# A change to a kernel

A Trainium2 kernel in Tile. Each change is traced through the code before it is run; then its result is given, and at the end why.

## The inputs

From the reference program:

~~~python
D_MODEL = 1024
BATCH = 1
SEQ = 512
DEPTH = 2
MIX_WIDTH = 2 * D_MODEL
N_GROUPS = 4
GROUP_WIDTH = MIX_WIDTH // N_GROUPS
N_IN_SPLITS = 10
IN_WIDTH = N_IN_SPLITS * GROUP_WIDTH
EPS = 1e-6
S5_CH = 16
S5_GROUPS = GROUP_WIDTH // S5_CH
S5_STATE = 64
S5_DT_MIN = 1e-3
S5_DT_MAX = 1e-1
DA_HEADS = 4
DA_HEAD_DIM = GROUP_WIDTH // DA_HEADS // 2
DA_V_DIM = 2 * DA_HEAD_DIM
ROPE_THETA = 500000.0
ROPE_DIMS = DA_HEAD_DIM // 4
Q_BLOCK = 128
LRU_BLOCKS = 8
LRU_BLOCK_DIM = GROUP_WIDTH // LRU_BLOCKS
LRU_C = 8.0
CONV_WIDTH = 4
MEM_TOKENS = 256
MEM_HEADS = 4
MEM_HEAD_DIM = GROUP_WIDTH // MEM_HEADS
kernel_name = "hymba_s5_diffattn_rglru_memory"
F32 = jnp.float32
~~~

The reference program's inputs, by name, type and shape:

~~~text
x: float32 [1, 512, 1024]
mem: float32 [1, 256, 1024]
positions: int32 [1, 512]
norm_g: float32 [2, 1024]
w_in: float32 [2, 1024, 5120]
w_out: float32 [2, 2048, 1024]
s5_lambda_re: float32 [2, 32, 64]
s5_lambda_im: float32 [2, 32, 64]
s5_log_dt: float32 [2, 32]
s5_b_re: float32 [2, 32, 64, 16]
s5_b_im: float32 [2, 32, 64, 16]
s5_c_re: float32 [2, 32, 16, 64]
s5_c_im: float32 [2, 32, 16, 64]
s5_d: float32 [2, 32, 16]
s5_w_glu: float32 [2, 512, 1024]
da_lambda_q1: float32 [2, 64]
da_lambda_k1: float32 [2, 64]
da_lambda_q2: float32 [2, 64]
da_lambda_k2: float32 [2, 64]
da_subln_g: float32 [2, 128]
lru_conv_w: float32 [2, 4, 512]
lru_conv_b: float32 [2, 512]
lru_w_a: float32 [2, 8, 64, 64]
lru_b_a: float32 [2, 512]
lru_w_x: float32 [2, 8, 64, 64]
lru_b_x: float32 [2, 512]
lru_lambda: float32 [2, 512]
mem_norm_g: float32 [2, 1024]
w_mem_kv: float32 [2, 1024, 1024]
final_norm_g: float32 [1024]
~~~

## The kernel

This version passes the check below. Parts that the changes do not touch are left out, as marked.

~~~python
import math
from contextlib import ExitStack
import numpy as np
import concourse.bass as bass
import concourse.tile as tile
from concourse import mybir
from concourse._compat import with_exitstack
F32 = mybir.dt.float32
F32R = mybir.dt.float32r
BF16 = mybir.dt.bfloat16
I32 = mybir.dt.int32
AF = mybir.ActivationFunctionType
ALU = mybir.AluOpType
AX = mybir.AxisListType
P = 128
D = 1024
L = 512
NT = L // P
DEPTH = 2
GW = 512
EPS = 1e-6
MEMT = 256
T = 4
NC = L // T
ROPE_THETA = 500000.0
ORDER = ["q v k kv cx au cg bg mq ag mg gl oAM0 oAM1 oBC0 oBC1".split(),
         "q k cx v kv au mq bg mg ag cg gl oAM0 oAM1 oBC0 oBC1".split()]
C_ID, C_DM, C_IF, C_KEEP, C_CM, C_END = 0, 128, 144, 152, 152, 280
def shape_constants():
    c = np.zeros((P, C_END), np.float32)
    c[:, C_ID:C_ID + 128] = np.eye(P)
    dm = np.zeros((2, T, 16, 16), np.float32)
    dm[:, 0] = np.eye(16)
    c[:, C_DM:C_DM + 16] = dm.reshape(P, 16)
    q, k = np.arange(P)[:, None], np.arange(P)[None, :]
    c[:, C_CM:C_CM + 128] = np.where(k > q, np.float32(-1e30), np.float32(0))
    c[:, C_IF:C_IF + 8] = (np.float32(ROPE_THETA)
                           ** (-np.arange(0, 16, 2, dtype=np.float32) / np.float32(16)))[None]
    return c
MEM_AHEAD = 2
BD_AHEAD = 3
S5P_AT = 2
D_MEM = (3, 2, 1)
D_S5 = (1, 1, 2, 2, 1, 2)
D_AT = 2
class Streams:
    def __init__(self):
        self.now = 0
        self.hook = lambda: None
        self.live = {}
    def start(self, name, gen):
        self.live[name] = [gen, self.now]
    def step(self, name):
        s = self.live[name]
        try:
            d = next(s[0])
            s[1] = self.now + (1 if d is None else d)
        except StopIteration:
            del self.live[name]
    def tick(self):
        self.now += 1
        self.hook()
        for name in list(self.live):
            if name in self.live and self.live[name][1] <= self.now:
                self.step(name)
    def join(self, *names):
        while any(n in self.live for n in names):
            self.tick()
@with_exitstack
def tile_kernel(ctx: ExitStack, tc: tile.TileContext, A, out):
    nc = tc.nc
    V, S, G, PE = nc.vector, nc.scalar, nc.gpsimd, nc.tensor
    const = ctx.enter_context(tc.tile_pool(name="const", bufs=1))
    wpool = ctx.enter_context(tc.tile_pool(name="wpool", bufs=2))
    big = ctx.enter_context(tc.tile_pool(name="big", bufs=14))
    mid = ctx.enter_context(tc.tile_pool(name="mid", bufs=4))
    sm2 = ctx.enter_context(tc.tile_pool(name="sm2", bufs=10))
    tiny = ctx.enter_context(tc.tile_pool(name="tiny", bufs=2))
    ps = ctx.enter_context(tc.tile_pool(name="ps", bufs=1, space=bass.MemoryType.PSUM))
    uid = [0]
    def nm(s):
        uid[0] += 1
        return f"{s}_{uid[0]}"
    def b8(shape, name, dtype=F32):
        return big.tile(shape, dtype, tag="b8", name=nm(name))
    def b4(shape, name, dtype=F32):
        return mid.tile(shape, dtype, tag="b4", name=nm(name))
    def b2(shape, name, dtype=F32):
        return sm2.tile(shape, dtype, tag="b2", name=nm(name))
    def ti(n, name):
        return tiny.tile([P, n], F32, tag=name, name=nm(name))
    def acc(shape=(P, 512)):
        return ps.tile(list(shape), F32, tag="acc", bufs=4, name=nm("acc"))
    def sc2(shape):
        return ps.tile(list(shape), F32, tag="sc", bufs=1, name=nm("sc"))
    def tp(shape=(P, 4, 128)):
        return ps.tile(list(shape), F32, tag="tp", bufs=2, name=nm("tp"))
    def ms(shape):
        return ps.tile(list(shape), F32, tag="tp", bufs=2, name=nm("ms"))
# ... lines 100 to 104 left out
    NRAW, NHI, NLO = 2, 3, 3
    def w_dma(upto):
        while loaded[0] < min(upto, len(pieces)):
            w_load(loaded[0])
            loaded[0] += 1
    def w_load(i):
        src = pieces[i]
        raw = wpool.tile([P, 1024], F32, tag="raw", bufs=NRAW, name=nm("raw"))
        if len(src.shape) == 3:
            nc.sync.dma_start(out=raw.rearrange("p (a b) -> p a b", a=src.shape[1]), in_=src)
        else:
            dst = raw.rearrange("p (a b c) -> p a b c", a=src.shape[1], b=src.shape[2])
            for j in range(src.shape[2]):
                nc.sync.dma_start(out=dst[:, :, j], in_=src[:, :, j])
        wbuf[i] = raw
    def w_split(i, pool_):
        while split[pool_] < min(i + 1, len(pieces)):
            j = split[pool_]
            split[pool_] += 1
            if pool_ == "hi":
                hi = wpool.tile([P, 1024], F32R, tag="whi", bufs=NHI, name=nm("whi"))
                S.copy(hi, wbuf[j])
                wbuf[j] = (wbuf[j], hi)
            else:
                w_split(j, "hi")
                raw, hi = wbuf[j]
                lo = wpool.tile([P, 1024], F32R, tag="wlo", bufs=NLO, name=nm("wlo"))
# ... lines 132 to 134 left out
    def w_use(i):
        w_split(i + NHI - 1, "hi")
        w_split(i + NLO - 1, "lo")
        return wbuf.pop(i)
    xr = A["x"].rearrange("o (t p) d -> p (o t) d", p=P)
    xd = ctx.enter_context(tc.tile_pool(name="xd", bufs=1, space=bass.MemoryType.DRAM)).tile([L, D], F32, tag="xd", name="xd")
    xdr = xd.rearrange("(t p) d -> p t d", p=P)
    xt = {}
    def new_x():
        xt[0] = b8([P, 2, D], "x")
        xt[1] = b8([P, 2, D], "x")
    def xs(t):
        return xt[t // 2][:, t % 2, :]
    new_x()
    cst = const.tile([P, C_KEEP], F32, tag="cst", name="cst")
# ... lines 150 to 152 left out
    def kview(w):
        return w.rearrange("(k p) c -> p k c", p=P)
    w_in, w_out = A["w_in"], A["w_out"]
    plan = []
    COL = {n: i * GW for i, n in enumerate(["au", "ag", "q", "k", "v", "bg", "cx", "cg", "mq", "mg"])}
    def add(l, n, u, ps_):
        plan.append((l, n, u, list(range(len(pieces), len(pieces) + len(ps_)))))
        pieces.extend(ps_)
    def cm_pieces(w, c0):
        v = kview(w[:, c0:c0 + 256])
        return [v[:, 0:4], v[:, 4:8]]
    def tm_pieces(w, c0):
        v = kview(w[:, c0:c0 + 512])
        return [v[:, 2 * i:2 * i + 2] for i in range(v.shape[1] // 2)]
    for l in range(DEPTH):
        for n in ORDER[l]:
            if n == "kv":
                for u in range(2):
                    add(l, "mk", u, cm_pieces(A["w_mem_kv"][l], 256 * u))
                add(l, "mv", 0, tm_pieces(A["w_mem_kv"][l], 512))
            elif n == "gl":
                w = A["s5_w_glu"][l].rearrange("(k p) (s c) -> p k s c", p=P, s=2)
                for u in range(2):
                    add(l, "gl", u, [w[:, 2 * i:2 * i + 2, :, 256 * u:256 * u + 256] for i in range(2)])
            elif n[0] == "o":
                ps_ = []
                for g in n[1:3]:
                    r0 = 512 * "ABCM".index(g)
                    ps_ += tm_pieces(w_out[l, r0:r0 + 512], 512 * int(n[3]))
                add(l, "o", n[1:], ps_)
            elif n in ("q", "k", "v", "au"):
                add(l, n, 0, tm_pieces(w_in[l], COL[n]))
            else:
                for u in range(2):
                    add(l, n, u, cm_pieces(w_in[l], COL[n] + 256 * u))
    eps_t = const.tile([P, 1], F32, tag="eps", name="eps")
    V.memset(eps_t, EPS)
    sq0 = ti(1, "sq0")
    S.activation(sq0, eps_t, AF.Sqrt)
    posi = const.tile([P, NT], I32, tag="posi", name="posi")
    nc.sync.dma_start(out=xs(0), in_=xr[:, 0, :])
    S.dma_start(out=grow, in_=A["norm_g"][0:1, :])
    ident = cst[:, C_ID:C_ID + 128]
    nc.sync.dma_start(out=cst[:, C_ID:C_KEEP], in_=A["consts"][:, C_ID:C_KEEP])
    for t in range(1, NT):
# ... lines 198 to 200 left out
    for half in range(2):
        PE.matmul(gnp[:, half], one, grow[:, 512 * half:512 * half + 512], start=True, stop=True)
    gnb = gnp.rearrange("p a b -> p (a b)")
    nc.sync.dma_start(out=posi, in_=A["positions"].rearrange("o (t p) -> p (o t)", p=P))
# ... lines 205 to 220 left out
    for i, n in enumerate(["da_lambda_q1", "da_lambda_k1", "da_lambda_q2", "da_lambda_k2"]):
        nc.sync.dma_start(out=dal[:, i], in_=A[n].partition_broadcast(P))
    def rstd_of(src, width, junk):
        ss = ti(1, "ss")
        S.activation(junk, src, AF.Square, accum_out=ss)
        sd = ti(1, "sd")
        S.activation(sd, ss, AF.Sqrt, scale=1.0 / width, bias=eps_t)
        r = ti(1, "rstd")
        V.reciprocal(r, sd)
        return r
    def norm_h(t):
        h = b4([P, D], "h")
        r = rstd_of(xs(t), D, h)
        scale_h(h, t, r)
        return h
    def scale_h(h, t, r):
        for half in range(2):
            c = slice(512 * half, 512 * half + 512)
            V.scalar_tensor_tensor(out=h[:, c], in0=xs(t)[:, c], scalar=r, in1=cur["gnb"][:, c], op0=ALU.mult, op1=ALU.mult)
    lastins = {}
    def transpose_split(h, hi, lo, c0):
        for half in range(2):
            pt = tp()
            for k in range(4):
                kk = half * 4 + k
                lastins["pe"] = PE.transpose(pt[:, k, :], h[:, kk * 128:(kk + 1) * 128], ident)
            dh = hi[half][:, :, c0:c0 + 128]
            lastins["act"] = S.copy(dh, pt)
            lastins["dve"] = V.tensor_tensor(out=lo[half][:, :, c0:c0 + 128], in0=pt, in1=dh, op=ALU.subtract)
    cur = {"gnb": gnb}
    def new_hT():
        cur["hi"] = [b8([P, 4, L], "hThi", F32R), b8([P, 4, L], "hThi", F32R)]
        cur["lo"] = [b8([P, 4, L], "hTlo", F32R), b8([P, 4, L], "hTlo", F32R)]
# ... lines 254 to 266 left out
    pv = const.tile([P, DEPTH, 81], F32, tag="pv", name="pv")
    S.copy(pv, pvp)
    lre, lim = pv[:, :, 0:16], pv[:, :, 16:32]
    def c32(name, n=16):
        return const.tile([P, DEPTH, n], F32, tag=name, name=name)
    def tt(o, a, b, op):
        V.tensor_tensor(out=o, in0=a, in1=b, op=op)
# ... lines 274 to 279 left out
    dsum = const.tile([P, 2, DEPTH], F32, tag="dsum", name="dsum")
# ... lines 281 to 288 left out
    S.activation(e4, e4, AF.Exp, scale=-1.0)
    ang = b2([P, 64], "ang")
    posf = const.tile([P, NT], F32, tag="posf", name="posf")
# ... lines 292 to 296 left out
    MAGIC = 12582912.0
# ... lines 298 to 311 left out
    sn = const.tile([P, 64], F32, tag="sn", name="sn")
    cs = const.tile([P, 64], F32, tag="cs", name="cs")
    S.activation(sn, ang, AF.Sin)
    S.activation(cs, ang, AF.Sin, scale=0.5)
# ... lines 316 to 321 left out
    apr = const.tile([P, DEPTH, 16, 5], F32, tag="apr", name="apr")
    api = const.tile([P, DEPTH, 16, 5], F32, tag="api", name="api")
# ... lines 324 to 327 left out
    apr2 = const.tile([P, 32, 4], F32, tag="apr2", name="apr2")
    api2 = const.tile([P, 32, 4], F32, tag="api2", name="api2")
    nlam = const.tile([P, DEPTH], F32, tag="nlam", name="nlam")
    sbg = const.tile([P, DEPTH], F32, tag="sbg", name="sbg")
    hb = c32("hb", 8)
    def params():
# ... lines 334 to 337 left out
        def cmul(o, a, b):
            tt(tA, apr[:, :, :, a], apr[:, :, :, b], ALU.mult)
            tt(tB, api[:, :, :, a], api[:, :, :, b], ALU.mult)
            tt(apr[:, :, :, o], tA, tB, ALU.subtract)
            tt(tA, apr[:, :, :, a], api[:, :, :, b], ALU.mult)
            tt(tB, api[:, :, :, a], apr[:, :, :, b], ALU.mult)
            tt(api[:, :, :, o], tA, tB, ALU.add)
# ... lines 345 to 352 left out
        def dbl(co, so, ci, si):
            tt(tA, si, si, ALU.mult)
            V.scalar_tensor_tensor(out=tB, in0=si, scalar=2.0, in1=ci, op0=ALU.mult, op1=ALU.mult)
            V.tensor_scalar(out=co, in0=tA, scalar1=-2.0, scalar2=1.0, op0=ALU.mult, op1=ALU.add)
            V.tensor_copy(so, tB)
# ... lines 358 to 364 left out
        V.reciprocal(rden, rden)
        V.tensor_scalar(out=nr, in0=apr[:, :, :, 1], scalar1=1.0, scalar2=None, op0=ALU.subtract)
        tt(tA, nr, lre, ALU.mult)
        tt(tB, ni, lim, ALU.mult)
# ... lines 369 to 371 left out
        tt(tB, nr, lim, ALU.mult)
        tt(tA, tA, tB, ALU.subtract)
        tt(f_im, tA, rden, ALU.mult)
        yield
        yield
        tt(nlam, dsum[:, 1, :], dsum[:, 0, :], ALU.subtract)
        LAM_INIT = [0.8 - 0.6 * math.exp(-0.3 * l) for l in range(DEPTH)]
        for l in range(DEPTH):
            V.tensor_scalar(out=nlam[:, l:l + 1], in0=nlam[:, l:l + 1], scalar1=-LAM_INIT[l], scalar2=None, op0=ALU.add)
        for l in range(DEPTH):
            V.tensor_scalar(out=sbg[:, l:l + 1], in0=pv[:, l, 32:33], scalar1=0.5 * (1.0 - LAM_INIT[l]), scalar2=None, op0=ALU.mult)
        V.tensor_scalar(out=z4, in0=e4, scalar1=2.0, scalar2=None, op0=ALU.add)
        V.reciprocal(z4, z4)
        tt(z4, z4, e4, ALU.mult)
        tt(zz, z4, z4, ALU.mult)
        V.tensor_scalar(out=pl, in0=zz, scalar1=2.0 / 17, scalar2=2.0 / 15, op0=ALU.mult, op1=ALU.add)
        for n in (13, 11, 9, 7, 5, 3, 1):
            if n in (11, 5):
                yield
            tt(pl, pl, zz, ALU.mult)
            V.tensor_scalar(out=pl, in0=pl, scalar1=2.0 / n, scalar2=None, op0=ALU.add)
        tt(pl, pl, z4, ALU.mult)
        V.tensor_scalar(out=cpos, in0=llam, scalar1=-1.0, scalar2=0.0, op0=ALU.mult, op1=ALU.max)
        tt(cpos, cpos, pl, ALU.add)
        V.tensor_scalar(out=hb, in0=pv[:, :, 53:61], scalar1=0.5, scalar2=None, op0=ALU.mult)
        V.tensor_scalar(out=cneg, in0=cpos, scalar1=-4.0, scalar2=None, op0=ALU.mult)
        V.tensor_scalar(out=cpos, in0=cpos, scalar1=4.0, scalar2=None, op0=ALU.mult)
    idb = const.tile([P, P], BF16, tag="idb", name="idb")
    cmb = const.tile([P, P], BF16, tag="cmb", name="cmb")
    V.tensor_copy(idb, ident)
    V.tensor_copy(cmb, cmk)
    nsum = const.tile([P, NT], F32, tag="nsum", name="nsum")
    mrs = const.tile([P, 2], F32, tag="mrs", name="mrs")
    WT = [const.tile([P, 4, 2, 64], F32, tag=f"WT{i}", name=f"WT{i}") for i in range(2)]
    VV = [const.tile([P, 4, 2, T, 16], F32, tag=f"VV{i}", name=f"VV{i}") for i in range(2)]
    MT = const.tile([P, 2, T, 4, 16], F32, tag="MT", name="MT")
    for t_ in WT + VV + [MT]:
        G.memset(t_, 0.0)
    late.close()
    def cm_block(rhs, nk, evac, ids, ncol=L):
        hi, lo = rhs
        a = [acc(), acc()]
        nh = nk // 2
        for hf, pid in enumerate(ids):
            whi, wlo = (w.rearrange("p (k c) -> p k c", k=nh) for w in w_use(pid))
            for j in range(2):
                c = slice(j * 128, (j + 1) * 128)
                i = 0
                for kk in range(nh):
                    k = hf * nh + kk
                    for w, h in ((whi, hi), (whi, lo), (wlo, hi)):
                        PE.matmul(a[j][:, :ncol], w[:, kk, c], h(k), start=(hf == 0 and i == 0),
                                  stop=(hf == 1 and i == 3 * nh - 1))
                        i += 1
                if hf == 1:
                    evac(j, a[j])
                yield
    def tm_block(lhs, evac, ids, tiles=NT, late=False):
        hi, lo = lhs
        a = [acc() for _ in range(tiles)]
        np_ = len(ids)
        wv = {}
        def mm(p, t):
            whi, wlo = wv[p]
            for kk in range(2):
                k = 2 * p + kk
                for i, (h, w) in enumerate(((hi, whi), (hi, wlo), (lo, whi))):
                    PE.matmul(a[t], h(k, t), w[:, kk, :], start=(p == 0 and kk == 0 and i == 0),
                              stop=(p == np_ - 1 and kk == 1 and i == 2))
            if p == np_ - 1:
                evac(t, a[t])
        def take(p):
            wv[p] = [w.rearrange("p (k c) -> p k c", k=2) for w in w_use(ids[p])]
        for p in range(np_ - 2 if late else np_):
            take(p)
            for t in range(tiles):
                mm(p, t)
                if t % 2 == 1:
                    yield
        if late:
            take(np_ - 2)
            take(np_ - 1)
            for t in range(tiles):
                mm(np_ - 2, t)
                mm(np_ - 1, t)
                yield
    def h_cm():
        hi, lo = cur["hi"], cur["lo"]
        return (lambda k: hi[k // 4][:, k % 4, :]), (lambda k: lo[k // 4][:, k % 4, :])
    def h_tm():
        hi, lo = cur["hi"], cur["lo"]
        return ((lambda k, t: hi[k // 4][:, k % 4, t * 128:(t + 1) * 128]),
                (lambda k, t: lo[k // 4][:, k % 4, t * 128:(t + 1) * 128]))
    def h_au():
        hi = [a.rearrange("p k (c s) -> p k s c", s=T) for a in cur["hi"]]
        lo = [a.rearrange("p k (c s) -> p k s c", s=T) for a in cur["lo"]]
        return ((lambda k, t: hi[k // 4][:, k % 4, t, :]), (lambda k, t: lo[k // 4][:, k % 4, t, :]))
    def qk_evac(dst):
        def f(t, a):
            z = b2([P, 8, 64], "qz")
            S.copy(z, a.rearrange("p (m d) -> p m d", d=64))
            z12 = z[:, :, 0:16].rearrange("p m (s f) -> p m s f", f=8)
            ca = rcos[:, t, :].unsqueeze(1).unsqueeze(1).to_broadcast([P, 8, 2, 8])
            sa = rsin[:, t, :].unsqueeze(1).unsqueeze(1).to_broadcast([P, 8, 2, 8])
            rab = b2([P, 2, 8, 2, 8], "rab")
            ra, rb = rab[:, 0], rab[:, 1]
            tt(ra, z12, ca, ALU.mult)
            tt(rb, z12, sa, ALU.mult)
            tt(z12[:, :, 0, :], ra[:, :, 0, :], rb[:, :, 1, :], ALU.subtract)
            tt(z12[:, :, 1, :], ra[:, :, 1, :], rb[:, :, 0, :], ALU.add)
            pend.append((dst, t, z, st.now))
        return f
    pend = []
    def flush_qk():
        while pend and st.now - pend[0][3] >= 2:
            dst, t, z, _ = pend.pop(0)
            pt = tp()
            for j in range(4):
                PE.transpose(pt[:, j, :], z[:, 2 * j:2 * j + 2, :].rearrange("p m d -> p (m d)"), ident)
            ts = slice(t * 128, (t + 1) * 128)
            if len(dst) == 1:
                S.copy(dst[0][:, :, ts], pt)
            else:
                for m in range(2):
                    own, oth = slice(m * 64, m * 64 + 64), slice(64 - m * 64, 128 - m * 64)
                    S.copy(dst[m][own, :, ts], pt[own])
                    tt(dst[m][oth, :, ts], pt[own], dst[m][own, :, ts], ALU.subtract)
    st.hook = flush_qk
    def attention(l, R):
# ... lines 501 to 505 left out
        oss = const.tile([P, 16], F32, tag="oss", name=nm("oss"))
# ... lines 507 to 509 left out
        live = {}
        qs_ = {}
        def q_parts(i):
            qi = qT[:, :, i * 128:(i + 1) * 128]
            qh = b4([P, 2, 4, 128], "qh", F32R)
            ql = b4([P, 2, 4, 128], "ql", F32R)
            for m in range(2):
                own, oth = slice(m * 64, m * 64 + 64), slice(64 - m * 64, 128 - m * 64)
                S.copy(qh[own, m], qi[own])
                S.copy(qh[oth, m], qi[own])
                tt(ql[own, m], qi[own], qh[own, m], ALU.subtract)
                tt(ql[oth, m], qi[own], qh[own, m], ALU.subtract)
            qs_[i] = (qh, ql)
        def scores(n):
            i, h = items[n]
            N = (i + 1) * 128
            M = max(N, 256)
# ... lines 527 to 550 left out
        def ptrans(n):
            i, h = items[n]
            e, rc, _ = live[n]
            pt = tp()
            for j in range(i + 1):
                PE.transpose(pt[:, j, :], e[:, 0, j * 128:(j + 1) * 128], ident)
            pT = b2([P, 4, 128], "pT")
            S.copy(pT[:, :i + 1, :], pt[:, :i + 1, :])
            live[n] = (None, rc, pT)
        def av(n):
            i, h = items[n]
            _, rc, pT = live.pop(n)
            a = ms((P, 128))
            for j in range(i + 1):
                PE.matmul(a, pT[:, j, :], v[:, j, h * 128:(h + 1) * 128], start=(j == 0), stop=(j == i))
            S.activation(o[:, h, i * 128:(i + 1) * 128], a, AF.Copy, scale=rc[:, 0:1])
            jk = b2([P, 128], "jk")
            S.activation(jk, a, AF.Square, scale=rc[:, 0:1], accum_out=oss[:, i * 4 + h:i * 4 + h + 1])
# ... lines 569 to 576 left out
    def attention_fin(l, R):
        o, oss, gate = R["o"], R["oss"], R["bg"]
        sd = const.tile([P, 16], F32, tag="osd", name=nm("osd"))
        S.activation(sd, oss, AF.Sqrt, scale=1.0 / 128, bias=eps_t)
        rs = const.tile([P, 16], F32, tag="ors", name=nm("ors"))
# ... lines 582 to 592 left out
    def gate_evac(g, u):
        def f(j, a):
            th = b2([P, L], "th")
            S.activation(th, a, AF.Tanh, scale=0.5)
            V.scalar_tensor_tensor(out=g[:, 2 * u + j, :], in0=th, scalar=1.0, in1=a, op0=ALU.add, op1=ALU.mult)
        return f
    def lru(l, R):
        while "par" in st.live:
            yield
        bd = R["bd"]
        xc = R["xc"]
        r_ = b8([P, 4, L], "lr")
        i_ = b8([P, 4, L], "li")
        for c in range(4):
            xh = b2([P, L], "xh", F32R)
            xl = b2([P, L], "xl", F32R)
            S.copy(xh, xc[:, c, :])
            tt(xl, xc[:, c, :], xh, ALU.subtract)
            for w, dst in enumerate((r_, i_)):
                p_ = tp((P, L))
                bh, bl = bd[w]
                PE.matmul(p_, bh[:, c, :], xh, start=True, stop=False)
                PE.matmul(p_, bh[:, c, :], xl, start=False, stop=False)
                PE.matmul(p_, bl[:, c, :], xh, start=False, stop=True)
                S.activation(dst[:, c, :], p_, AF.Tanh, scale=0.5, bias=hb[:, l, 4 * w + c:4 * w + c + 1])
            yield
        for c in range(4):
            V.scalar_tensor_tensor(out=xc[:, c, :], in0=i_[:, c, :], scalar=1.0, in1=xc[:, c, :], op0=ALU.add, op1=ALU.mult)
            S.activation(i_[:, c, :], r_[:, c, :], AF.Tanh, scale=cpos[:, l, c:c + 1], bias=cpos[:, l, c:c + 1])
        yield
        for c in range(4):
            S.activation(r_[:, c, :], r_[:, c, :], AF.Exp, scale=cneg[:, l, c:c + 1], bias=cneg[:, l, c:c + 1])
            a2 = b2([P, L], "a2")
            S.activation(a2, r_[:, c, :], AF.Square)
            V.scalar_tensor_tensor(out=i_[:, c, :], in0=a2, scalar=1.0, in1=i_[:, c, :], op0=ALU.add, op1=ALU.mult)
            yield
        S.activation(i_.rearrange("p c t -> p (c t)"), i_.rearrange("p c t -> p (c t)"), AF.Sqrt)
        yield
        for c in range(4):
            tt(xc[:, c, :], xc[:, c, :], i_[:, c, :], ALU.mult)
            V.tensor_tensor_scan(out=i_[:, c, :], data0=r_[:, c, :], data1=xc[:, c, :], initial=0.0, op0=ALU.mult, op1=ALU.add)
            yield
        R["yc"] = i_
    def gated(y, g, scale, c):
        V.scalar_tensor_tensor(out=g[:, c, :], in0=y[:, c, :], scalar=scale, in1=g[:, c, :], op0=ALU.mult, op1=ALU.mult)
    def mem_prep(l, R):
        mt = [b4([P, D], "mt"), b4([P, D], "mt")]
        for t in range(2):
            nc.sync.dma_start(out=mt[t], in_=A["mem"].rearrange("o (t p) d -> p (o t) d", p=P)[:, t, :])
        mg = b4([P, D], "mg")
        S.dma_start(out=mg, in_=A["mem_norm_g"][l, :].partition_broadcast(P))
        R["mt"], R["mgb"] = mt, mg
    def mem_norm(l, R):
# ... lines 646 to 661 left out
        R["mhi"], R["mlo"] = mhi, mlo
    def split_evac(hi, lo, a):
        S.copy(hi, a)
        tt(lo, a, hi, ALU.subtract)
    def mem_attention(l, R):
# ... lines 667 to 671 left out
        for h in range(4):
            s = sc2((P, NT, MEMT))
            for t in range(NT):
                ts = slice(t * 128, (t + 1) * 128)
                for i, (q, k) in enumerate(((qmh, kmh), (qmh, kml), (qml, kmh))):
                    PE.matmul(s[:, t, :], q[:, h, ts], k[:, h, :], start=(i == 0), stop=(i == 2))
            mx = ti(4, "mmx")
            V.tensor_reduce(out=mx, in_=s, op=ALU.max, axis=AX.X)
            nmx = ti(4, "mnx")
            V.tensor_scalar(out=nmx, in0=mx, scalar1=-scale, scalar2=None, op0=ALU.mult)
            e = b4([P, NT, MEMT], "me")
            sm = ti(4, "msm")
            for t in range(NT):
                S.activation(e[:, t, :], s[:, t, :], AF.Exp, bias=nmx[:, t:t + 1], scale=scale, accum_out=sm[:, t:t + 1])
            rc = ti(4, "mrc")
            V.reciprocal(rc, sm)
            for t in range(NT):
                S.activation(e[:, t, :], e[:, t, :], AF.Copy, scale=rc[:, t:t + 1])
            yield D_MEM[0]
            pT = b8([P, 2, 2, L], "mpT", F32R)
            for mb in range(2):
                pt = tp()
                for t in range(NT):
                    PE.transpose(pt[:, t, :], e[:, t, mb * 128:(mb + 1) * 128], ident)
                split_evac(pT[:, 0, mb], pT[:, 1, mb], pt.rearrange("p t q -> p (t q)"))
            yield D_MEM[1]
            y = tp((P, L))
            i = 0
            for mb in range(2):
                for v_, j in ((vmh, 0), (vmh, 1), (vml, 0)):
                    PE.matmul(y, v_[:, mb, h * 128:(h + 1) * 128], pT[:, j, mb, :], start=(i == 0), stop=(i == 5))
                    i += 1
            V.scalar_tensor_tensor(out=gate[:, h, :], in0=y, scalar=0.5, in1=gate[:, h, :], op0=ALU.mult, op1=ALU.mult)
            yield D_MEM[2]
    def s5_load(l, R):
        B = [b2([P, 32, 16], "B") for _ in range(2)]
        Cw = b2([P, 4, 2, 64], "Cw")
        for i, n in enumerate(("s5_b_re", "s5_b_im")):
            src = A[n][l].rearrange("g p h -> p g h")
            nc.sync.dma_start(out=B[0][i * 64:(i + 1) * 64], in_=src)
            nc.sync.dma_start(out=B[1][64 - i * 64:128 - i * 64], in_=src)
        for i, n in enumerate(("s5_c_re", "s5_c_im")):
            nc.sync.dma_start(out=Cw[:, :, i], in_=A[n][l].rearrange("(b g) h p -> (g h) b p", b=4))
        R["B"], R["Cw"] = B, Cw
    bbx = const.tile([P, 32, 16], F32, tag="bbx", name="bbx")
    cs_ = const.tile([P, 32, 16], F32, tag="cs_", name="cs_")
    cc_ = const.tile([P, 2, 16, 16], F32, tag="cc_", name="cc_")
    tab0 = const.tile([P, 2, 16, 16], F32, tag="tab0", name="tab0")
    tab1 = const.tile([P, 2, 16, 8], F32, tag="tab1", name="tab1")
    def bc(ap, axis, shape):
        return ap.unsqueeze(axis).to_broadcast(shape)
    def s5_params(l, R):
        while "par" in st.live:
            yield
        B, Cw = R["B"], R["Cw"]
        f2 = b2([P, 2, 32], "f2")
        f2_re, f2_im = f2[:, 0], f2[:, 1]
        for dst, src in ((apr2, apr), (api2, api), (f2_re, f_re), (f2_im, f_im)):
            for half in range(2):
                for g in range(2):
                    oh, ih = slice(half * 64, (half + 1) * 64), slice(g * 64, (g + 1) * 64)
                    if len(src.shape) == 4:
                        S.copy(dst[oh].rearrange("p (q g) d -> p q g d", g=2)[:, :, g], src[ih, l, :, 0:4])
                    else:
                        S.copy(dst[oh].rearrange("p (q g) -> p q g", g=2)[:, :, g], src[ih, l])
            yield
        t1 = b2([P, 32, 16], "t1")
        t2 = b2([P, 32, 16], "t2")
        fr = bc(f2_re, 2, [P, 32, 16])
        fi = bc(f2_im, 2, [P, 32, 16])
        V.tensor_scalar(out=B[1][0:64], in0=B[1][0:64], scalar1=-1.0, scalar2=None, op0=ALU.mult)
        tt(t1, B[0], fr, ALU.mult)
        tt(t2, B[1], fi, ALU.mult)
        yield
        tt(bbx, t1, t2, ALU.add)
        yield
        pc = tp((P, 4, 128))
        for b in range(4):
            PE.transpose(pc[:, b], Cw[:, b].rearrange("p i c -> p (i c)"), ident)
        for i in range(2):
            hs = slice(i * 64, (i + 1) * 64)
            S.activation(cs_[hs].rearrange("p (b g) h -> p b (g h)", b=4), pc[hs], AF.Copy, scale=1.0 if i == 0 else -1.0)
        for i in range(2):
            for g in range(2):
                S.copy(cc_[g * 64:(g + 1) * 64, i], cs_[i * 64:(i + 1) * 64].rearrange("p (q g) h -> p q g h", g=2)[:, :, g])
        yield
        cn, sn_ = ph_c[:, l, :], ph_s[:, l, :]
        for tab, size in ((tab0, 16), (tab1, 8)):
# ... lines 760 to 762 left out
            while n < size:
                cb, sb = bc(cn, 2, [P, 16, n]), bc(sn_, 2, [P, 16, n])
                u1, u2 = t1[:, 0:16, :n], t2[:, 0:16, :n]
                tt(u1, tab[:, 0, :, 0:n], cb, ALU.mult)
                tt(u2, tab[:, 1, :, 0:n], sb, ALU.mult)
                tt(tab[:, 0, :, n:2 * n], u1, u2, ALU.subtract)
                tt(u1, tab[:, 1, :, 0:n], cb, ALU.mult)
                tt(u2, tab[:, 0, :, 0:n], sb, ALU.mult)
                tt(tab[:, 1, :, n:2 * n], u1, u2, ALU.add)
                n *= 2
                c2, s2, q2 = ti(16, "cn"), ti(16, "sn"), ti(16, "q2")
                tt(q2, sn_, sn_, ALU.mult)
                V.scalar_tensor_tensor(out=s2, in0=sn_, scalar=2.0, in1=cn, op0=ALU.mult, op1=ALU.mult)
                V.tensor_scalar(out=c2, in0=q2, scalar1=-2.0, scalar2=1.0, op0=ALU.mult, op1=ALU.add)
                cn, sn_ = c2, s2
                yield
    def au_evac(au):
        def f(s, a):
            S.copy(au[:, :, :, T - 1 - s, :].rearrange("p q g h -> p (q g) h"), a.rearrange("p (a h) -> p a h", h=16))
        return f
    def s5(l, R):
        au = R["au"]
        U = b8([P, 16, NC], "U")
        for f in range(4):
            pt = tp()
            for j in range(4):
                q = 4 * f + j
                PE.transpose(pt[:, j, :], au[:, q].rearrange("p g r h -> p (g r h)"), ident)
            S.copy(U[:, 4 * f:4 * f + 4, :], pt)
            yield
        yg = b8([P, T, 16, 2, 16], "yg")
        xp = [b2([P, 4, NC], f"xp{i}") for i in range(2)]
        for i in range(2):
            V.memset(xp[i][:, :, 0], 0.0)
        def w_rows(f):
            sh = [P, 8, T, 16]
            gs8 = slice(8 * f, 8 * f + 8)
            t1 = b2(sh, "wt1")
            t2 = b2(sh, "wt2")
            tt(t1, bc(apr2[:, gs8], 3, sh), bc(bbx[:, gs8], 2, sh), ALU.mult)
            bby = tiny.tile([P, 8, 16], F32, tag="bby", bufs=1, name=nm("bby"))
            for i in range(2):
                hs, ot = slice(i * 64, i * 64 + 64), slice(64 - i * 64, 128 - i * 64)
                S.activation(bby[hs], bbx[ot, gs8], AF.Copy, scale=-1.0 if i == 0 else 1.0)
            tt(t2, bc(api2[:, gs8], 3, sh), bc(bby, 2, sh), ALU.mult)
            tt(t1, t1, t2, ALU.add)
            return t1.rearrange("p (q g) d h -> p q (g d h)", g=2)
        def w_turn(f, wd):
            pt = tp()
            for j in range(4):
                PE.transpose(pt[:, j, :], wd[:, j], ident)
            pk = ms((P, 4, 2, 16))
            for j in range(4):
                PE.matmul(pk[:, j].rearrange("p g h -> p (g h)"), wd[:, j],
                          cs_[:, 8 * f + 2 * j:8 * f + 2 * j + 2, :].rearrange("p g h -> p (g h)"), start=True, stop=True)
            for i in range(2):
                for g in range(2):
                    hs = slice(g * 64, (g + 1) * 64)
                    S.copy(WT[i][hs, :, g, :], pt[hs, :, i * 64:(i + 1) * 64])
            kq = tiny.tile([P, 4, 16], F32, tag="kq", bufs=1, name=nm("kq"))
            tt(kq, bc(pv[:, l, 65 + 4 * f:69 + 4 * f], 2, [P, 4, 16]), bc(cst[:, C_DM:C_DM + 16], 1, [P, 4, 16]), ALU.mult)
            for g in range(2):
                hs = slice(g * 64, (g + 1) * 64)
                tt(kq[hs], pk[hs, :, g], kq[hs], ALU.add)
            return kq
        def kernel_rows(kq):
            for t in range(T):
                n = 16 * (t + 1)
                for g in range(2):
                    G.dma_start(out=MT[g * 64 + 64 - n:g * 64 + 64, g, t], in_=kq[g * 64:g * 64 + n])
        def c_weights(f):
            qs = slice(4 * f, 4 * f + 4)
            sh = [P, 4, T, 16]
            t1 = b2(sh, "wt1")
            t2 = b2(sh, "wt2")
            a_r = bc(apr[:, l, qs, 1:5], 3, sh)
            a_i = bc(api[:, l, qs, 1:5], 3, sh)
            c_r = bc(cc_[:, 0, qs], 2, sh)
            c_i = bc(cc_[:, 1, qs], 2, sh)
            for dst, x1, x2, op in ((VV[0], a_r, a_i, ALU.add), (VV[1], a_i, a_r, ALU.subtract)):
                tt(t1, x1, c_r, ALU.mult)
                tt(t2, x2, c_i, ALU.mult)
                for g in range(2):
                    hs = slice(g * 64, (g + 1) * 64)
                    tt(dst[hs, :, g], t1[hs], t2[hs], op)
        def states(f):
            B = sc2((P, 2, 4, NC))
            for j in range(4):
                for i in range(2):
                    PE.matmul(B[:, i, j, :], WT[i][:, j].rearrange("p g c -> p (g c)"), U[:, 4 * f + j, :], start=True, stop=True)
            return B
        def outputs(f):
            y = tp()
            for j in range(4):
                PE.matmul(y[:, j, :], U[:, 4 * f + j, :], MT[:, :, :, j, :], start=True, stop=False)
                for i in range(2):
                    PE.matmul(y[:, j, :], xp[i][:, j, :], VV[i][:, j].rearrange("p g t h -> p (g t h)"),
                              start=False, stop=(i == 1))
            S.copy(yg[:, :, 4 * f:4 * f + 4].rearrange("p t q g h -> p t (q g) h"),
                   y.rearrange("p q (g t h) -> p t (q g) h", g=2, t=T))
        def turned(f, B):
            qs = slice(4 * f, 4 * f + 4)
            u = b2([P, 4, NC], "u")
            tcq = b2([P, 4, NC], "tcq")
            tsq = b2([P, 4, NC], "tsq")
            s4 = [P, 4, 8, 16]
            v4 = [a.rearrange("p q (a b) -> p q a b", b=16) for a in (u, tcq, tsq)]
            f0 = [bc(tab0[:, i, qs], 2, s4) for i in range(2)]
            f1 = [bc(tab1[:, i, qs], 3, s4) for i in range(2)]
            tt(v4[1], f0[0], f1[0], ALU.mult)
            tt(v4[0], f0[1], f1[1], ALU.mult)
            tt(tcq, tcq, u, ALU.subtract)
            tt(v4[2], f0[1], f1[0], ALU.mult)
            tt(v4[0], f0[0], f1[1], ALU.mult)
            tt(tsq, tsq, u, ALU.add)
            xr_ = [b2([P, 4, NC], f"xr{i}") for i in range(2)]
            tt(xr_[0], B[:, 0], tcq, ALU.mult)
            tt(u, B[:, 1], tsq, ALU.mult)
            tt(xr_[0], xr_[0], u, ALU.add)
            tt(xr_[1], B[:, 1], tcq, ALU.mult)
            tt(u, B[:, 0], tsq, ALU.mult)
            tt(xr_[1], xr_[1], u, ALU.subtract)
            return xr_, u, tcq, tsq
        def scans(f, xr_):
            for j in range(4):
                dec = mag4[:, l, 4 * f + j:4 * f + j + 1].to_broadcast([P, NC])
                for i in range(2):
                    V.tensor_tensor_scan(out=xr_[i][:, j, :], data0=dec, data1=xr_[i][:, j, :], initial=0.0,
                                         op0=ALU.mult, op1=ALU.add)
        def turned_back(xr_, u, tcq, tsq):
            m = NC - 1
            tcm, tsm, v = tcq[:, :, :m], tsq[:, :, :m], u[:, :, :m]
            xm = [a[:, :, :m] for a in xr_]
            xo = [a[:, :, 1:] for a in xp]
            tt(xo[0], xm[0], tcm, ALU.mult)
            tt(v, xm[1], tsm, ALU.mult)
            tt(xo[0], xo[0], v, ALU.subtract)
            tt(xo[1], xm[0], tsm, ALU.mult)
            tt(v, xm[1], tcm, ALU.mult)
            V.scalar_tensor_tensor(out=xo[1], in0=xo[1], scalar=-1.0, in1=v, op0=ALU.mult, op1=ALU.subtract)
        wd = w_rows(0)
        yield D_S5[0]
        kq = w_turn(0, wd)
        yield D_S5[1]
        for f in range(4):
            B = states(f)
            if f:
                outputs(f - 1)
            kernel_rows(kq)
            x_ = turned(f, B)
            yield D_S5[2]
            scans(f, x_[0])
            if f < 3:
                wd = w_rows(f + 1)
                turned_back(*x_)
                yield D_S5[3]
                c_weights(f)
            else:
                c_weights(f)
                turned_back(*x_)
                yield D_S5[3]
            yield D_S5[4]
            if f < 3:
                kq = w_turn(f + 1, wd)
                yield D_S5[5]
        outputs(3)
        yield
        yhi = b8([P, 4, L], "yhi", F32R)
        ylo = b8([P, 4, L], "ylo", F32R)
        ygf = yg.rearrange("p t q g h -> p t (q g h)")
        for c in range(4):
            pt = tp()
            for t in range(T):
                PE.transpose(pt[:, t, :], ygf[:, t, c * 128:(c + 1) * 128], ident)
            yf = b2([P, NC, T], "yf")
            S.activation(yf.rearrange("p c t -> p t c"), pt, AF.Gelu_apprx_tanh)
            yff = yf.rearrange("p c t -> p (c t)")
            S.copy(yhi[:, c, :], yff)
            tt(ylo[:, c, :], yff, yhi[:, c, :], ALU.subtract)
            if c == 3:
                S.activation(ti(1, "sq0"), yff[:, 0:1], AF.Exp)
            yield
        R["yhi"], R["ylo"] = yhi, ylo
    def split_mixed(m, R, key):
        hi = b8([P, 4, L], "mxh", F32R)
        lo = b8([P, 4, L], "mxl", F32R)
        R[key] = (hi, lo)
        for c in range(4):
            S.copy(hi[:, c, :], m[:, c, :])
            tt(lo[:, c, :], m[:, c, :], hi[:, c, :], ALU.subtract)
            yield
    def run(gen):
        for _ in gen:
            st.tick()
    Rl = [dict() for _ in range(DEPTH)]
    def run_split(g, R):
        for _ in split_mixed(R[{"A": "ag", "B": "bg", "C": "cg", "M": "mg"}[g]], R, g):
            pass
    def lru_load(l, R):
# ... lines 962 to 964 left out
        for w, n in enumerate(("lru_w_a", "lru_w_x")):
            src = A[n][l].rearrange("(c b) i j -> b i c j", b=2)
            for b in range(2):
                G.dma_start(out=bd[w][b * 64:(b + 1) * 64, :, b * 64:(b + 1) * 64], in_=src[b])
        R["bd"] = []
        for w in range(2):
            bh = b2([P, 4, 128], "bh", F32R)
            bl = b2([P, 4, 128], "bl", F32R)
            S.copy(bh, bd[w])
            tt(bl, bd[w], bh, ALU.subtract)
            R["bd"].append((bh, bl))
    def glu_evac(R):
        def f(j, a):
            R["glu"].append(a)
        return f
    def s5p_start(l):
        s5_load(l, Rl[l])
        st.start("s5p", s5_params(l, Rl[l]))
    st.start("par", params())
    s5p_start(0)
    for pi, (l, n, u, ids) in enumerate(plan):
        R = Rl[l]
        if any(p[0] == l and p[1] == "mk" for p in plan[pi:pi + MEM_AHEAD]) and "memn" not in R:
            R["memn"] = True
            if l == 0:
                mem_prep(l, R)
# ... lines 991 to 993 left out
        if n in ("q", "k"):
            R[n + "T"] = [b8([P, 4, L], "qT")] if n == "q" else [b8([P, 4, L], "kT", F32R) for _ in range(2)]
            run(tm_block(h_tm(), qk_evac(R[n + "T"]), ids))
        elif n == "v":
            vt = R["v"] = b8([P, NT, 512], "v")
            def v_evac(t, a, vt=vt):
                S.copy(vt[:, t, :], a)
            run(tm_block(h_tm(), v_evac, ids))
        elif n == "cx":
            if u == 0:
                R["xc"] = b8([P, 4, L], "xc")
            xct = R["xc"]
            def cx_evac(j, a, u=u, xct=xct, l=l):
                c = 2 * u + j
                cx = b2([P, L], "cx")
                S.copy(cx, a)
                def tap(i):
                    return pv[:, l, 33 + 4 * i + c:34 + 4 * i + c]
                S.activation(xct[:, c, :], a, AF.Identity, scale=tap(3), bias=pv[:, l, 49 + c:50 + c])
                for i in range(3):
                    V.scalar_tensor_tensor(out=xct[:, c, 3 - i:], in0=cx[:, :L - 3 + i], scalar=tap(i), in1=xct[:, c, 3 - i:],
                                           op0=ALU.mult, op1=ALU.add)
            run(cm_block(h_cm(), 8, cx_evac, ids))
            if u == 1:
                st.start("lru", lru(l, R))
        elif n == "au":
            R["au"] = b8([P, 16, 2, T, 16], "au")
            run(tm_block(h_au(), au_evac(R["au"]), ids))
            def s5_all(l=l, R=R):
                while "s5p" in st.live:
                    yield
                yield from s5(l, R)
            st.start("s5", s5_all())
        elif n in ("ag", "bg", "cg", "mg"):
            if u == 0:
                R[n] = b8([P, 4, L], n)
            run(cm_block(h_cm(), 8, gate_evac(R[n], u), ids))
            if u == 1:
                if n == "cg":
                    def cfin(l=l, R=R):
                        while "lru" in st.live:
                            yield
                        for c in range(4):
                            gated(R["yc"], R["cg"], 0.25, c)
                            yield
                    st.start("cfin", cfin())
                elif n == "mg":
                    st.start("mem", mem_attention(l, R))
                elif n == "bg":
                    def bfin(l=l, R=R):
                        while "attn" in st.live:
                            yield
                        yield from attention_fin(l, R)
                    st.start("bfin", bfin())
        elif n == "mk":
            if u == 0:
                st.join("memn")
                R["kv"] = [b8([P, 2048], "kv", F32R) for _ in range(2)]
            kvt = R["kv"]
            mhi, mlo = R["mhi"], R["mlo"]
            def mk_evac(j, a, u=u, kvt=kvt):
                split_evac(*(x[:, (2 * u + j) * 256:(2 * u + j + 1) * 256] for x in kvt), a[:, :256])
            run(cm_block(((lambda k, m=mhi: m[:, k, :]), (lambda k, m=mlo: m[:, k, :])), 8, mk_evac, ids, ncol=MEMT))
        elif n == "mv":
            kvt = R["kv"]
            mhi, mlo = R["mhi"], R["mlo"]
            def mv_evac(t, a, kvt=kvt):
                split_evac(*(x[:, 1024 + t * 512:1024 + (t + 1) * 512] for x in kvt), a)
            run(tm_block(((lambda k, t, m=mhi: m[:, k, t * 128:(t + 1) * 128]),
                          (lambda k, t, m=mlo: m[:, k, t * 128:(t + 1) * 128])), mv_evac, ids, tiles=2))
        elif n == "mq":
            if u == 0:
                R["qm"] = [b8([P, 4, L], "qm", F32R) for _ in range(2)]
            qmt = R["qm"]
            def mq_evac(j, a, u=u, qmt=qmt):
                split_evac(*(x[:, 2 * u + j, :] for x in qmt), a)
# ... lines 1070 to 1096 left out
        if n == "o":
# ... lines 1098 to 1113 left out
                def nextsplit(R=R, gs=ORDER[l][-2][1:3]):
                    for g in gs:
                        while any(w in st.live for w in waits[g]):
                            yield
                        yield from split_mixed(R[tile_of[g]], R, g)
# ... lines 1119 to 1133 left out
            hs = {}
            def o_evac(t, a, half=half, last=last, l=l, hs=hs):
                x_ = [xs(t)[:, 0:512], xs(t)[:, 512:1024]]
                xc_ = x_[half]
# ... lines 1138 to 1167 left out
_INS = ["x", "mem", "positions", "norm_g", "w_in", "w_out",
# ... lines 1169 to 1172 left out
def kernel(**inputs):
# ... lines 1174 to 1177 left out
    for name in _INS:
        a = np.ascontiguousarray(inputs[name])
        arrays[f"in_{name}_dram"] = a
        aps[name] = nc.dram_tensor(f"in_{name}_dram", a.shape, mybir.dt.from_np(a.dtype), kind="ExternalInput").ap()
    c = shape_constants()
    arrays["in_consts_dram"] = c
    aps["consts"] = nc.dram_tensor("in_consts_dram", c.shape, F32, kind="ExternalInput").ap()
    o = nc.dram_tensor("out_0_dram", (1, L, D), F32, kind="ExternalOutput").ap()
# ... lines 1186 to 1190 left out
~~~

## The check

Each version is built for the chip and then run in the instruction-level simulator with its race detector on. The run must end, and the outputs must be finite and agree with the reference within bounds. A version can fail by a data race, a semaphore race, a deadlock, NaN or inf, wrong values, a read of memory that it has not written, or a refusal by the build. The simulator fills memory that was never written with NaN and refuses most reads of bytes that still belong to an earlier tile. Tile gives a tile its slot at its first write; tiles of one tag take their slots in the order in which the code first writes them, while other ready work may be reordered; a deadlock over slots is found when the kernel is built.

## Change 1, to the kernel above

~~~diff
--- before.py
+++ after.py
@@ -42,6 +42,8 @@
 S5P_AT = 2
 D_MEM = (3, 2, 1)
 D_S5 = (1, 1, 2, 2, 1, 2)
+D_U = 4
+D_YL = 4
 D_AT = 2
 class Streams:
     def __init__(self):
@@ -180,7 +182,7 @@
                     r0 = 512 * "ABCM".index(g)
                     ps_ += tm_pieces(w_out[l, r0:r0 + 512], 512 * int(n[3]))
                 add(l, "o", n[1:], ps_)
-            elif n in ("q", "k", "v", "au"):
+            elif n in ("q", "k", "v"):
                 add(l, n, 0, tm_pieces(w_in[l], COL[n]))
             else:
                 for u in range(2):
@@ -403,8 +405,8 @@
     nsum = const.tile([P, NT], F32, tag="nsum", name="nsum")
     mrs = const.tile([P, 2], F32, tag="mrs", name="mrs")
     WT = [const.tile([P, 4, 2, 64], F32, tag=f"WT{i}", name=f"WT{i}") for i in range(2)]
-    VV = [const.tile([P, 4, 2, T, 16], F32, tag=f"VV{i}", name=f"VV{i}") for i in range(2)]
-    MT = const.tile([P, 2, T, 4, 16], F32, tag="MT", name="MT")
+    VV = [const.tile([P, 4, T, 2, 16], F32, tag=f"VV{i}", name=f"VV{i}") for i in range(2)]
+    MT = const.tile([P, 4, T, 2, 16], F32, tag="MT", name="MT")
     for t_ in WT + VV + [MT]:
         G.memset(t_, 0.0)
     late.close()
@@ -462,10 +464,6 @@
         hi, lo = cur["hi"], cur["lo"]
         return ((lambda k, t: hi[k // 4][:, k % 4, t * 128:(t + 1) * 128]),
                 (lambda k, t: lo[k // 4][:, k % 4, t * 128:(t + 1) * 128]))
-    def h_au():
-        hi = [a.rearrange("p k (c s) -> p k s c", s=T) for a in cur["hi"]]
-        lo = [a.rearrange("p k (c s) -> p k s c", s=T) for a in cur["lo"]]
-        return ((lambda k, t: hi[k // 4][:, k % 4, t, :]), (lambda k, t: lo[k // 4][:, k % 4, t, :]))
     def qk_evac(dst):
         def f(t, a):
             z = b2([P, 8, 64], "qz")
@@ -713,6 +711,7 @@
         for i, n in enumerate(("s5_c_re", "s5_c_im")):
             nc.sync.dma_start(out=Cw[:, :, i], in_=A[n][l].rearrange("(b g) h p -> (g h) b p", b=4))
         R["B"], R["Cw"] = B, Cw
+    s5dram = ctx.enter_context(tc.tile_pool(name="s5dram", bufs=2, space=bass.MemoryType.DRAM))
     bbx = const.tile([P, 32, 16], F32, tag="bbx", name="bbx")
     cs_ = const.tile([P, 32, 16], F32, tag="cs_", name="cs_")
     cc_ = const.tile([P, 2, 16, 16], F32, tag="cc_", name="cc_")
@@ -776,21 +775,24 @@
                 V.tensor_scalar(out=c2, in0=q2, scalar1=-2.0, scalar2=1.0, op0=ALU.mult, op1=ALU.add)
                 cn, sn_ = c2, s2
                 yield
-    def au_evac(au):
-        def f(s, a):
-            S.copy(au[:, :, :, T - 1 - s, :].rearrange("p q g h -> p (q g) h"), a.rearrange("p (a h) -> p a h", h=16))
+    def au_evac(R, u):
+        def f(j, a):
+            c = 2 * u + j
+            ac = R["au"][:, c]
+            S.copy(ac, a.rearrange("p (c r) -> p r c", r=T))
+            G.dma_start(out=R["aud"][c * P:(c + 1) * P], in_=ac)
         return f
     def s5(l, R):
-        au = R["au"]
         U = b8([P, 16, NC], "U")
-        for f in range(4):
-            pt = tp()
-            for j in range(4):
-                q = 4 * f + j
-                PE.transpose(pt[:, j, :], au[:, q].rearrange("p g r h -> p (g r h)"), ident)
-            S.copy(U[:, 4 * f:4 * f + 4, :], pt)
-            yield
-        yg = b8([P, T, 16, 2, 16], "yg")
+        src = R["aud"].rearrange("(q g h) s c -> g s h q c", q=16, g=2)
+        for g in range(2):
+            for r in range(T):
+                k = g * 64 + r * 16
+                G.dma_start(out=U[k:k + 16], in_=src[g, T - 1 - r])
+        yg = b8([P, 4, 4, NC], "yg")
+        yhi = b8([P, 4, L], "yhi", F32R)
+        ylo = b8([P, 4, L], "ylo", F32R)
+        yield D_U
         xp = [b2([P, 4, NC], f"xp{i}") for i in range(2)]
         for i in range(2):
             V.memset(xp[i][:, :, 0], 0.0)
@@ -829,7 +831,7 @@
             for t in range(T):
                 n = 16 * (t + 1)
                 for g in range(2):
-                    G.dma_start(out=MT[g * 64 + 64 - n:g * 64 + 64, g, t], in_=kq[g * 64:g * 64 + n])
+                    G.dma_start(out=MT[g * 64 + 64 - n:g * 64 + 64, :, t, g], in_=kq[g * 64:g * 64 + n])
         def c_weights(f):
             qs = slice(4 * f, 4 * f + 4)
             sh = [P, 4, T, 16]
@@ -844,7 +846,7 @@
                 tt(t2, x2, c_i, ALU.mult)
                 for g in range(2):
                     hs = slice(g * 64, (g + 1) * 64)
-                    tt(dst[hs, :, g], t1[hs], t2[hs], op)
+                    tt(dst[hs, :, :, g], t1[hs], t2[hs], op)
         def states(f):
             B = sc2((P, 2, 4, NC))
             for j in range(4):
@@ -854,12 +856,25 @@
         def outputs(f):
             y = tp()
             for j in range(4):
-                PE.matmul(y[:, j, :], U[:, 4 * f + j, :], MT[:, :, :, j, :], start=True, stop=False)
+                PE.matmul(y[:, j, :], MT[:, j].rearrange("p t g h -> p (t g h)"), U[:, 4 * f + j, :], start=True, stop=False)
                 for i in range(2):
-                    PE.matmul(y[:, j, :], xp[i][:, j, :], VV[i][:, j].rearrange("p g t h -> p (g t h)"),
+                    PE.matmul(y[:, j, :], VV[i][:, j].rearrange("p t g h -> p (t g h)"), xp[i][:, j, :],
                               start=False, stop=(i == 1))
-            S.copy(yg[:, :, 4 * f:4 * f + 4].rearrange("p t q g h -> p t (q g) h"),
-                   y.rearrange("p q (g t h) -> p t (q g) h", g=2, t=T))
+            S.copy(yg[:, f], y)
+            yd = s5dram.tile([4, 32, T, NC], F32, tag="yd", name=nm("yd"))
+            for t in range(T):
+                G.dma_start(out=yd[:, :, t].rearrange("j k c -> k j c"), in_=yg[32 * t:32 * t + 32, f])
+            yl = b2([P, T, NC], "yl")
+            G.dma_start(out=yl, in_=yd.rearrange("j k t c -> (j k) t c"))
+            return yl
+        def gelu(f, yl):
+            yf = b2([P, NC, T], "yf")
+            S.activation(yf.rearrange("p c t -> p t c"), yl, AF.Gelu_apprx_tanh)
+            yff = yf.rearrange("p c t -> p (c t)")
+            S.copy(yhi[:, f, :], yff)
+            tt(ylo[:, f, :], yff, yhi[:, f, :], ALU.subtract)
+            if f == 3:
+                S.activation(ti(1, "sq0"), yff[:, 0:1], AF.Exp)
         def turned(f, B):
             qs = slice(4 * f, 4 * f + 4)
             u = b2([P, 4, NC], "u")
@@ -904,10 +919,11 @@
         yield D_S5[0]
         kq = w_turn(0, wd)
         yield D_S5[1]
+        yl = None
         for f in range(4):
             B = states(f)
             if f:
-                outputs(f - 1)
+                yl = outputs(f - 1)
             kernel_rows(kq)
             x_ = turned(f, B)
             yield D_S5[2]
@@ -921,27 +937,16 @@
                 c_weights(f)
                 turned_back(*x_)
                 yield D_S5[3]
+            if f:
+                gelu(f - 1, yl)
             yield D_S5[4]
             if f < 3:
                 kq = w_turn(f + 1, wd)
                 yield D_S5[5]
-        outputs(3)
-        yield
-        yhi = b8([P, 4, L], "yhi", F32R)
-        ylo = b8([P, 4, L], "ylo", F32R)
-        ygf = yg.rearrange("p t q g h -> p t (q g h)")
-        for c in range(4):
-            pt = tp()
-            for t in range(T):
-                PE.transpose(pt[:, t, :], ygf[:, t, c * 128:(c + 1) * 128], ident)
-            yf = b2([P, NC, T], "yf")
-            S.activation(yf.rearrange("p c t -> p t c"), pt, AF.Gelu_apprx_tanh)
-            yff = yf.rearrange("p c t -> p (c t)")
-            S.copy(yhi[:, c, :], yff)
-            tt(ylo[:, c, :], yff, yhi[:, c, :], ALU.subtract)
-            if c == 3:
-                S.activation(ti(1, "sq0"), yff[:, 0:1], AF.Exp)
-            yield
+        yl = outputs(3)
+        yield D_YL
+        gelu(3, yl)
+        yield
         R["yhi"], R["ylo"] = yhi, ylo
     def split_mixed(m, R, key):
         hi = b8([P, 4, L], "mxh", F32R)
@@ -1017,8 +1022,12 @@
             if u == 1:
                 st.start("lru", lru(l, R))
         elif n == "au":
-            R["au"] = b8([P, 16, 2, T, 16], "au")
-            run(tm_block(h_au(), au_evac(R["au"]), ids))
+            if u == 0:
+                R["au"] = b8([P, 4, T, NC], "au")
+                R["aud"] = s5dram.tile([GW, T, NC], F32, tag="aud", name=nm("aud"))
+            run(cm_block(h_cm(), 8, au_evac(R, u), ids))
+            if u == 0:
+                continue
             def s5_all(l=l, R=R):
                 while "s5p" in st.live:
                     yield
~~~

### Trace

1. Hunks, in order.
- `D_U = 4`, `D_YL = 4`: two tick delays.
- Plan: `au` leaves the `tm_pieces` list, so it becomes two `cm_pieces` entries (u=0,1).
- `VV` becomes [P,4,T,2,16] and `MT` becomes [P,4,T,2,16]; byte counts are unchanged.
- `h_au` is removed.
- A DRAM pool `s5dram` (bufs=2) gets tags `aud` and `yd`.
- `au_evac` writes `R["au"][:, c]` and a DMA to `aud`.
- `s5` start: PE transposes into `U` become eight DMAs from `aud`; `yg` is [P,4,4,NC]; `yhi`/`ylo` are named early.
- `kernel_rows` and `c_weights` use the new index order.
- `outputs` swaps operands, copies to `yg`, bounces through `yd`, and returns `yl` (tag b2).
- `gelu` is split out and called per f; the tail is shortened.
- `au` branch: two passes, with `continue` at u=0.

2. Plan and weights. `cm_pieces(w_in[l], COL["au"]+256*u)` gives two [128,4,256] pieces, 1024 columns each, which fits `raw` [P,1024]. Four pieces in all, as before. `cm_block` views each with k=4, c=256. It fits.

3. `au_evac`. For u=0,j=0, c=0; for u=1,j=1, c=3. PSUM `a` is [128 channels, 512 times]. `a.rearrange("p (c r) -> p r c", r=T)` gives [128,4,128] with time = 4c+r. `ac` is [128,T,NC], and `aud[c*P:(c+1)*P]` is [128,4,128]. Four calls cover rows 0 to 511. ScalarE reads PSUM and writes SBUF in fp32, and the DMA touches no PSUM: legal.

4. Does `U` hold the old rows? The old code put sample s in slot T-1-s, and partition after the transpose was (g r h). Now k = g*64+r*16 receives `src[g, T-1-r]`, of shape [h 16, q 16, c 128], from channel q*32+g*16+h. First trip g=0,r=0: rows 0..15, sample 3. Middle g=0,r=3: rows 48..63, sample 0. Last g=1,r=3: rows 112..127, sample 0. All 128 rows are written, with the same meaning.

5. Are the `U` loads ordered behind the `aud` writes? The Trainium skill (DMA page) says that two DMAs on one queue are not ordered and that the completion semaphore is what orders them. `aud` is a pool tile, so its write and read accesses are tracked and the wait is generated. `s5` is started after `run(cm_block(...))` for u=1, so all four writes are traced before the first load. Closed by `R["aud"] = s5dram.tile(...)` together with that code order.

6. `MT`. Destination `MT[g*64+64-n:g*64+64, :, t, g]` is [n,4,16]; `kq[g*64:g*64+n]` is [n,4,16]. For t=0,g=0, n=16: rows 48..63. For t=3,g=1, n=64: rows 64..127. The remainder stays zero from `G.memset(t_, 0.0)`. `VV`: `dst[hs, :, :, g]` is [64,4,4,16], equal to `t1[hs]`; the start partitions of output and both inputs are alike. The other g half stays zero.

7. Matmul. Stationary `MT[:, j]` flattens contiguously to 128 columns (t g h); moving `U[:, 4f+j, :]` is 128 wide. Output partition is t*32+g*16+h, column c. The two `xp` matmuls use `VV[i][:, j]` flattened the same way, giving the transpose of the former product. Does `start=True` for j=1 hurt j=0 in the same bank? The Trainium skill (PSUM page) says only bits are cleared, not data, and j=0's group has already stopped. Its sum remains.

8. The bounce. `yg[32*t:32*t+32, f]` is [32,4,128]; `yd[:, :, t].rearrange("j k c -> k j c")` is [32,4,128]. t=0..3 fill all of [4,32,4,128]. `yl` partition is j*32+k, that is channel f*128+(j,g,h), as the old chunk c=f had. `gelu` reads `yl` [P,T,NC] into `yf` viewed as p t c. Shapes and times agree. `yd` is four tiles per layer, and no later `yd` feeds the first `yl`.

9. Which `yl` goes to which `gelu`? At f=1 `outputs(0)` sets `yl` and `gelu(0, yl)` follows in the same trip; f=3 gives `gelu(2)`; the tail does `outputs(3)` and `gelu(3)`. At f=0 `if f:` skips both. `yhi` blocks 0..3 are all written before `R["yhi"]` is set, and a join on the stream keeps its consumer later.

10. b2 slots (10). At f=1 after `turned`: xp 2, `yl` 1, u/tcq/tsq 3, xr 2, total 8; `w_rows` adds wt1, wt2, total 10. `turned_back` then frees 5. At f=3 `c_weights` comes first: 8+2=10 again. Exactly full, so could a `th` or `pT` held by another stream close a cycle? `th` is read by the next instruction of its evac. `turned_back` first-writes no b2 tile, so it may run ahead of a blocked `wt1` and release five. `pT` is released by `av`, which needs a `tp` slot and no b2 slot for its matmuls. No cycle appears in the printed lines; s5_params(1) could also hold `B`, `Cw`, and its start lies in left-out lines.

11. b8 slots (14). `au` now ends with its DMAs, before `U` is first written: one fewer there. `yhi`, `ylo` take slots at `gelu(0)` rather than after `outputs(3)`: two more for about three trips. Layer 0 near `ag`: hT 4, kv 2, cg, bg, qm 2, U, yg, yhi, ylo = 14 (taking x and the attention tiles as released and cfin as finished), so `ag` would be the 15th. Does its release depend on `ag`? `U` and `yg` are released by `outputs(3)`, which needs tp, b2 and `s5dram`, no new b8. Blocked gate evacs hold `th` tiles (up to 4) and acc banks, but `s5` uses no acc. With two `th` held at f=3 the b2 count is 10; `wt1` waits, yet `turned_back(3)` needs only the scans and `outputs(2)` and frees five. So the stall drains. In layer 1, `mpT` queues behind `ag` and drains likewise, through `U`, `yg`, then the head's own release.

12. The `continue` at u=0 skips the left-out lines 1070 to 1096 for that entry; what they hold is not printed. The u=1 entry reaches them.

13. G queue neighbours: the `U` loads, `yd` writes, `yl` load and `kernel_rows`. None waits for a later G entry: the `yl` load needs `yd`, and `kernel_rows(kq)` needs `w_turn`, done earlier. MT's overwrite follows `outputs(f-1)`'s reads, as tracked.

14. Weighing. Indices, shapes and legality close. The riskiest new access is the DRAM round trip `yd` to `yl`, closed by the pool tile's tracked write-then-read. The remaining doubt is slot pressure in b8 and b2 where attention, s5_params and the plan hooks are unseen. The forecast is a pass, with a build-time deadlock as the main alternative.

Verdict before the run: it passes the check (chance of passing: 77 in 100).

### Result

The version deadlocked.

~~~text
DeadlockException: Deadlock detected!
Tile acc_1335_7022 (needed by I-7030, InstMatmult from kernel.py::425) is waiting for a slot of tag 'acc' of pool 'ps' (bufs=4); all of that tag's slots are held by acc_1289_6730, acc_1290_6731, acc_1312_6876, acc_1313_6877.
Tile mg_1288_6729 (needed by I-6822, InstTensorScalarPtr from kernel.py::595) is waiting for a slot of tag 'b8' of pool 'big' (bufs=14); all of that tag's slots are held by U_1155_6074, bg_1219_6372, hThi_782_4278, hThi_783_4279, hTlo_784_4280, hTlo_785_4281, kv_975_5343, kv_976_5344, li_940_5128, qm_1137_6019, qm_1138_6020, yg_1156_6083, yhi_1157_6084, ylo_1158_6085.
Tile whi_1352_7115 (needed by I-7116, InstTensorCopy from kernel.py::128) is waiting for a slot of tag 'whi' of pool 'wpool' (bufs=3); all of that tag's slots are held by whi_1314_6878, whi_1326_6963, whi_1337_7024.
Tile raw_1354_7119 (needed by I-7120, InstDMACopy from kernel.py::116) is waiting for a slot of tag 'raw' of pool 'wpool' (bufs=2); all of that tag's slots are held by raw_1328_6967, raw_1339_7028.
Tile sc_1381_7306 (needed by I-7307, InstMatmult from kernel.py::675) is waiting for a slot of tag 'sc' of pool 'ps' (bufs=1); all of that tag's slots are held by sc_1357_7151.
If the tiles on a line above must be live at the same time, raise bufs= for their tag or give some of them another tag.
  line 1195, in kernel: with tile.TileContext(nc) as tc:
~~~

## Trying a fix

In layer 1, `mg_1288` is the fifteenth `b8` tile. The four `acc` holders are its gate evacs, so `acc_1335` of `ag` waits. The `th` tiles of `ag` cannot be written, and `b2` tiles first written later in code queue behind them: those of `turned(3)`. Hence `sc_1357`, read by `turned(3)`, stays held and blocks `sc_1381` of `mem_attention`; `outputs(3)` never frees `U` and `yg`. Step 11 missed this order. Calling `gelu(0, yl)` inside the loop set it off, putting `yhi` and `ylo` ahead of `mg`. A repair must first write both after `outputs(3)` without keeping four `yl` in `b2`. Columns `4 * f` to `4 * f + 3` of `U` are dead after `outputs(f)`, so they can hold both the result and its reload, which also removes `yg`.

~~~diff
--- before.py
+++ after.py
@@ -790,5 +790,4 @@
                 k = g * 64 + r * 16
                 G.dma_start(out=U[k:k + 16], in_=src[g, T - 1 - r])
-        yg = b8([P, 4, 4, NC], "yg")
         yhi = b8([P, 4, L], "yhi", F32R)
         ylo = b8([P, 4, L], "ylo", F32R)
@@ -861,11 +860,10 @@
                     PE.matmul(y[:, j, :], VV[i][:, j].rearrange("p t g h -> p (t g h)"), xp[i][:, j, :],
                               start=False, stop=(i == 1))
-            S.copy(yg[:, f], y)
+            uf = U[:, 4 * f:4 * f + 4]
+            S.copy(uf, y)
             yd = s5dram.tile([4, 32, T, NC], F32, tag="yd", name=nm("yd"))
             for t in range(T):
-                G.dma_start(out=yd[:, :, t].rearrange("j k c -> k j c"), in_=yg[32 * t:32 * t + 32, f])
-            yl = b2([P, T, NC], "yl")
-            G.dma_start(out=yl, in_=yd.rearrange("j k t c -> (j k) t c"))
-            return yl
+                G.dma_start(out=yd[:, :, t].rearrange("j k c -> k j c"), in_=U[32 * t:32 * t + 32, 4 * f:4 * f + 4])
+            G.dma_start(out=uf, in_=yd.rearrange("j k t c -> (j k) t c"))
         def gelu(f, yl):
             yf = b2([P, NC, T], "yf")
@@ -920,9 +918,8 @@
         kq = w_turn(0, wd)
         yield D_S5[1]
-        yl = None
         for f in range(4):
             B = states(f)
             if f:
-                yl = outputs(f - 1)
+                outputs(f - 1)
             kernel_rows(kq)
             x_ = turned(f, B)
@@ -938,13 +935,12 @@
                 turned_back(*x_)
                 yield D_S5[3]
-            if f:
-                gelu(f - 1, yl)
             yield D_S5[4]
             if f < 3:
                 kq = w_turn(f + 1, wd)
                 yield D_S5[5]
-        yl = outputs(3)
+        outputs(3)
         yield D_YL
-        gelu(3, yl)
+        for f in range(4):
+            gelu(f, U[:, 4 * f:4 * f + 4])
         yield
         R["yhi"], R["ylo"] = yhi, ylo
~~~

At `mg` the listed holders fall from 14 to 11; with `mg` and `ag` there are 13, leaving one slot for `mpT`. `yhi` and `ylo` now follow the first write of `cg`, whose progress frees four `hT` tiles without help from `s5`. The `b2` load falls by `yl`. New risks are reusing columns of `U`, which tracked accesses order, four `yf` tiles waiting together, and unseen consumers in left-out lines. A pass is likelier than another slot cycle. Chance of passing: 77 in 100.

The patched version passed the check.

The run confirms that the build orders every instruction and that values and races pass; it was not run on a chip. It does not confirm the link that the message leaves unnamed, that `sc_1357` belongs to `turned(3)`'s input. The patch cures the fault. It gives up the per-trip `gelu` overlap and the separate `yg`: all four splits now follow `outputs(3)`. No hunk, the `U` reuse included, was tested alone.

Two phrases before the run were too strong. The progress of `cg` is not free of s5: its `th` tiles share tag `b2` with the tiles of `turned(3)`, which come earlier in code order. And "must" names one repair: others, such as more `b8` slots if they fit, were not tried.

## Why change 1 failed

The deciding rule, from the check's text, is that tiles of one tag are first written in code order, so a tile whose writer is blocked also holds back later tiles of its tag. Before the change `yhi` and `ylo` were first written only after `outputs(3)`, the last use of `U`, so neither could take a slot ahead of `mg` while the s5 loop was still running.

On a chip. The build stops while the instructions are being ordered, so no program exists and nothing reaches a chip.

The trace in hindsight. Step 11 went wrong. It counted layer 0 to 14, then said of layer 1 "`mpT` queues behind `ag` and drains likewise", without listing layer 1's tiles or following its order, where `mg` precedes `ag` and `cg`, and `li` still waits for `cg`. That list already reaches 14 before `mg`.

It also took "`s5` uses no acc" to mean that s5 runs on. Yet it had written that `outputs(3)` needs b2, and a `th` in `b2` follows an acc matmul: `S.activation(th, a, AF.Tanh, scale=0.5)`. Following tag order would have joined the two. It also weighed two held `th` tiles after allowing "up to 4"; with `xp` 2 and `yl` 1, four leave three of the ten b2 slots for the five tiles of `turned`. The message names no `b2` shortage, so the order is what decided.

Step 10 relied on `th` being read by the next instruction of its evac, but for `mg` that instruction is the one that waits. It counted b2 totals but not their order, and left out `yf = b2(...)` of `gelu`, which did not decide the case. Step 14 named the slot pressure only as a doubt.

To carry over. When a change makes long-lived tiles be first written earlier, list that tag's holders in every layer's own order at the next first write. Then check whether the work that would free a slot has tiles of another tag queued behind something that waits for that write.
